# A change to a kernel

A Trainium2 kernel in raw Bass. Each change is traced through the code before it is run; then its result is given, and at the end why.

## The inputs

From the reference program:

~~~python
D_MODEL = 2048
BATCH = 1
SEQ = 256
DEPTH = 2
MIX_WIDTH = D_MODEL
SWA_WIDTH = MIX_WIDTH // 2
DN_WIDTH = MIX_WIDTH - SWA_WIDTH
HEAD_DIM = 64
N_Q_HEADS = SWA_WIDTH // HEAD_DIM
KV_GROUP = 8
N_KV_HEADS = N_Q_HEADS // KV_GROUP
WINDOW = 128
BLOCK = 128
ROPE_THETA = 10000.0
DN_HEAD_DIM = 128
DN_HEADS = DN_WIDTH // DN_HEAD_DIM
CONV_WIDTH = 4
CHUNK = 64
N_EXPERTS = 16
N_GROUPS = 4
EXPERTS_PER_GROUP = N_EXPERTS // N_GROUPS
TOP_K = 2
D_EXPERT = D_MODEL // 4
ALPHA = (2 * DEPTH) ** 0.25
BETA_INIT = (8 * DEPTH) ** -0.25
LN_EPS = 1e-5
RMS_EPS = 1e-6
SWA_KV_DIM = N_KV_HEADS * HEAD_DIM
DN_QKV_DIM = 3 * DN_WIDTH
PROJ_SIZES = (SWA_WIDTH, SWA_KV_DIM, SWA_KV_DIM, DN_QKV_DIM, DN_WIDTH, DN_HEADS, DN_HEADS)
PROJ_DIM = sum(PROJ_SIZES)
kernel_name = "hymba_swa_sink_gdn_grouped_moe_deepnorm"
_drawn_inputs = setup_inputs
def setup_inputs(seed: int = 0) -> dict:
    key = jax.random.key(seed)
    ks = jax.random.split(key, 20)
    f32 = jnp.float32
    def nrm(k, shape, scale):
        return jax.random.normal(k, shape, f32) * scale
    x = nrm(ks[0], (BATCH, SEQ, D_MODEL), 1.0)
    positions = jnp.broadcast_to(jnp.arange(SEQ, dtype=jnp.int32), (BATCH, SEQ))
    w_in = nrm(ks[1], (DEPTH, D_MODEL, PROJ_DIM), D_MODEL ** -0.5)
    attn_sinks = nrm(ks[2], (DEPTH, N_Q_HEADS), 0.5)
    conv_w = nrm(ks[3], (DEPTH, CONV_WIDTH, DN_QKV_DIM), CONV_WIDTH ** -0.5)
    a_log = jnp.log(jax.random.uniform(ks[4], (DEPTH, DN_HEADS), f32, 1.0, 16.0))
    dt = jnp.exp(jax.random.uniform(ks[5], (DEPTH, DN_HEADS), f32, math.log(1e-3), math.log(1e-1)))
    dt_bias = dt + jnp.log(-jnp.expm1(-dt))
    dn_norm_w = 1.0 + nrm(ks[6], (DEPTH, DN_HEAD_DIM), 0.02)
    w_out = nrm(ks[7], (DEPTH, MIX_WIDTH, D_MODEL), MIX_WIDTH ** -0.5 * BETA_INIT)
    ln1_g = 1.0 + nrm(ks[8], (DEPTH, D_MODEL), 0.02)
    ln1_b = nrm(ks[9], (DEPTH, D_MODEL), 0.02)
    router_w = nrm(ks[10], (D_MODEL, N_EXPERTS), D_MODEL ** -0.5)
    router_bias = nrm(ks[11], (N_EXPERTS,), 0.01)
    w_gate = nrm(ks[12], (DEPTH, N_EXPERTS, D_MODEL, D_EXPERT), D_MODEL ** -0.5)
    w_up = nrm(ks[13], (DEPTH, N_EXPERTS, D_MODEL, D_EXPERT), D_MODEL ** -0.5)
    w_down = nrm(ks[14], (DEPTH, N_EXPERTS, D_EXPERT, D_MODEL), D_EXPERT ** -0.5 * BETA_INIT)
    ln2_g = 1.0 + nrm(ks[15], (DEPTH, D_MODEL), 0.02)
    ln2_b = nrm(ks[16], (DEPTH, D_MODEL), 0.02)
    return {"x": x, "positions": positions, "w_in": w_in, "attn_sinks": attn_sinks,
            "conv_w": conv_w, "a_log": a_log, "dt_bias": dt_bias, "dn_norm_w": dn_norm_w,
            "w_out": w_out, "ln1_g": ln1_g, "ln1_b": ln1_b, "router_w": router_w,
            "router_bias": router_bias, "w_gate": w_gate, "w_up": w_up, "w_down": w_down,
            "ln2_g": ln2_g, "ln2_b": ln2_b}
def setup_inputs(seed=0):
    import zlib
    import numpy as np
    out = dict(_drawn_inputs(seed))
    spreads = {}
    factors = {'attn_sinks': 4.108, 'dn_norm_w': 3.969}
    for name, (base, spread) in spreads.items():
        noise = np.random.default_rng([zlib.crc32(name.encode()), seed]).standard_normal(out[name].shape)
        drawn = base * np.exp(spread * noise) if base else spread * noise
        out[name] = jnp.asarray(drawn.astype(out[name].dtype))
    for name, factor in factors.items():
        out[name] = (out[name] * factor).astype(out[name].dtype)
    return out
~~~

## The kernel

This version passes the check below. Parts that the changes do not touch are left out, as marked.

~~~python
from contextlib import ExitStack
import numpy as np
import concourse.bass as bass
from concourse import mybir
F32 = mybir.dt.float32
F32R = mybir.dt.float32r
I32 = mybir.dt.int32
ACT = mybir.ActivationFunctionType
ALU = mybir.AluOpType
AX = mybir.AxisListType
P = 128
WINDOW = 128
HEAD_DIM = 64
# ... lines 14 to 18 left out
RING = 6
# ... lines 20 to 22 left out
        self.sem, self.per = sem, per
    def at(self, turn, n):
        return turn * self.per + n
class Steps:
    def __init__(self, eng, counted, turn):
        self.eng, self.counted, self.turn, self.n = eng, counted, turn, 0
    def do(self, ins):
        self.n += 1
        return ins.then_inc(self.counted.sem, 1)
    def sync(self):
        self.eng.wait_ge(self.counted.sem, self.counted.at(self.turn, self.n))
# ... lines 34 to 36 left out
    def close(self):
        if self.counted.per != self.n:
            raise ValueError(f"{self.counted.sem.name} takes {self.n} steps a turn, not {self.counted.per}")
# ... lines 40 to 44 left out
def trunk(nc, x_in, positions, w_in, attn_sinks, conv_w, a_log, dt_bias, dn_norm_w, w_out, ln1_g, ln1_b,
          router_w, router_bias, w_gate, w_up, w_down, ln2_g, ln2_b, out):
    depth, D, proj_dim = w_in.shape
    T = x_in.shape[1]
    NT = T // P
    KC = D // P
# ... lines 51 to 57 left out
    n_exp = router_w.shape[1]
# ... lines 59 to 62 left out
    TURNS = n_exp + EXTRA
    assert n_exp % 2 == 0 and EXTRA % 2 == 0
    ALPHA = float((2 * depth) ** 0.25)
    HALF = n_dn // 2
    PANEL = 512
    PIECE = 4 * PANEL
# ... lines 69 to 74 left out
    IN_PANELS = [("q", 0), ("q", PANEL), ("kv", off_kv)]
    IN_PANELS += [("dn", off_dn + which * dn_dim + half * PANEL) for half in range(2) for which in range(3)]
    IN_PANELS += [("z", off_z), ("z", off_z + PANEL)]
    N_IN = len(IN_PANELS)
    N_OUT = D // PANEL
    MIX_PIECES = 4 * (N_IN + N_OUT)
    ORDER = [(i, j) for i in range(N_IN) for j in range(4)]
    ORDER += [(i, j) for i in (N_IN, N_IN + 1) for j in range(2)]
    ORDER += [(i, j) for j in (2, 3) for i in (N_IN, N_IN + 1)]
    ORDER += [(i, j) for i in (N_IN + 2, N_IN + 3) for j in range(4)]
    assert len(ORDER) == MIX_PIECES
    SCATTER_BANKS = [4, 5, 6, 7, 1, 3, 4, 1]
    GATHER_BANKS = [2, 3, 0, 1]
    DOWN_ORDER = [1, 2, 3, 0]
    NORM_BANKS = [4, 6, 7, 5]
# ... lines 90 to 95 stand in the diff
    LEVELS = P.bit_length() - 1
    N_FLAGS = 3 * n_exp
    AB_AT, TAPS_AT, COLS_AT = T, T + 64, T + 64 + 12 * n_dn
    assert COLS_AT + 2 * depth * KC <= PANEL
    ctx = ExitStack()
    with ctx:
        def sb(name, shape, dt=F32):
            return ctx.enter_context(nc.sbuf_tensor(name, shape, dt))
        def signal(name, per):
            return Signal(ctx.enter_context(nc.semaphore(name)), per)
        ring = sb("ring", [P, RING, PIECE])
        x_nat = sb("x_nat", [P, NT, D])
        x_t = sb("x_t", [P, KC * T])
# ... lines 109 to 112 left out
        region_a = sb("region_a", [P, 7168])
# ... lines 114 to 127 left out
        y_hi = nc.alloc_sbuf_tensor_at("y_hi", [P, D], F32R, offset=region_a_at + 4 * 1792)
        y_lo = nc.alloc_sbuf_tensor_at("y_lo", [P, D], F32R, offset=region_a_at + 4 * (1792 + D))
        scat_rows = nc.alloc_sbuf_tensor_at("scat_rows", [P, NT * P], F32R,
                                            offset=region_a_at + 4 * (1792 + 2 * D))
        scat = scat_rows[:, :].rearrange("p (t c) -> p t c", t=NT)
        assert 1792 + 2 * D + NT * P <= 6144
        region_b = sb("region_b", [P, 6144])
        qkv_t = region_b[:, :].rearrange("p (f w h t) -> p f w h t", f=2, w=3, h=HALF)
        region_cd = sb("region_cd", [P, 2 * NT * q_dim])
        region_c = region_cd[:, 0:NT * q_dim]
        q_rot = region_c[:, :].rearrange("p (t n) -> p t n", t=NT)
        z_act = q_rot
        region_d = region_cd[:, NT * q_dim:]
        q_t = region_d[:, :].rearrange("p (c t) -> p c t", t=T)
# ... lines 142 to 148 stand in the diff
        k_t = sb("k_t", [P, n_kv, T])
        v_rot = sb("v_rot", [P, 2 * PANEL])
        rot_a = v_rot[:, 0:PANEL]
        rot_b = v_rot[:, PANEL:2 * PANEL]
        conv_sq = sb("conv_sq", [P, 4 * PANEL])
        conv_y = conv_sq[:, 0:2 * PANEL].rearrange("p (a c) -> p a c", a=2)
        square = conv_sq[:, 2 * PANEL:].rearrange("p (a c) -> p a c", a=2)
# ... lines 156 to 161 left out
        pick2 = prob_flat[:, 1024:1024 + 2 * P].rearrange("p (t s) -> p t s", t=NT)
# ... lines 163 to 183 left out
        before = sb("before", [P, EPG, EPG])
# ... lines 185 to 194 left out
        zero = sb("zero", [P, 1])
# ... lines 196 to 221 left out
        mean_var = sb("mean_var", [P, NT, 2])
# ... lines 223 to 244 left out
        bank = [ctx.enter_context(nc.psum_tensor(f"bank{i}", [P, PANEL], F32)) for i in range(8)]
# ... lines 246 to 250 left out
        rope_act = signal("rope_act", 0)
        rope_dve = signal("rope_dve", 0)
        rope_steps = signal("rope_steps", 0)
# ... lines 254 to 259 stand in the diff
        ln1_loaded = signal("ln1_loaded", 32)
        affine_loaded = signal("affine_loaded", 32)
        xt_done = signal("xt_done", 16)
        xt_act = signal("xt_act", 10)
        xt_dve = signal("xt_dve", 6)
        proj_done = signal("proj_done", 2 * (N_IN + N_OUT))
        proj_read = signal("proj_read", N_IN + N_OUT - 2)
# ... lines 267 to 319 left out
        o_ready = signal("o_ready", 2)
# ... lines 321 to 323 left out
        to_done = signal("to_done", 4)
# ... lines 325 to 333 left out
        ln_done = signal("ln_done", 4)
        part_done = signal("part_done", 2)
        part_read = signal("part_read", 2)
        logit_done = signal("logit_done", 1)
# ... lines 338 to 350 left out
        scat_put = signal("scat_put", 8)
        scat_added = signal("scat_added", 8)
        scat_ready = signal("scat_ready", 1)
# ... lines 354 to 357 left out
        down_done = signal("down_done", 4)
        hi_ready = signal("hi_ready", 4)
        y_ready = signal("y_ready", 4)
        stored = signal("stored", 0)
        w_in_v = w_in.rearrange("l (k p) n -> l p k n", p=P)
        w_out_v = w_out.rearrange("l (k p) n -> l p k n", p=P)
        w_gate_v = w_gate.rearrange("l e (p j k) f -> (l e) p j (k f)", p=P, k=4)
        w_up_v = w_up.rearrange("l e (p j k) f -> (l e) p j (k f)", p=P, k=4)
# ... lines 366 to 374 stand in the diff
            s = Steps(pool, pool_steps, 0)
            def select(ap, op, fill, base, pattern):
                s.link(pool.affine_select(out=ap, in_=ap, compare_op=op, fill=fill, base=base,
# ... lines 378 to 386 left out
            pool.sem_inc(consts.sem, 1)
# ... lines 388 to 449 left out
        def _(sp):
            with nc.allow_non_contiguous_dma(reason="256 positions, one for each token's partition"):
                sp.dma_start(pos_i[:, :], positions.rearrange("b (t p) -> p (b t)", p=P)).then_inc(pos_loaded.sem, 16)
            for t in range(NT):
                sp.dma_start(x_nat[:, t, :], x_in[0, t * P:(t + 1) * P, :]).then_inc(x_loaded[t].sem, 16)
            for w, a in enumerate((ln2_g, ln2_b)):
                sp.dma_start(ln2_rows[w * depth * KC:(w + 1) * depth * KC, :], a.rearrange("l (k p) -> (l k) p", p=P))\
# ... lines 457 to 490 stand in the diff
                first = sp.snap(l * (MIX_PIECES - 1) + pairs0 * PAIR_COUNTED) if l else 0
                def row(a):
                    return a[bass.ds(l, 1)].rearrange("a n -> (a n)").partition_broadcast(P)
                for n, (i, j) in enumerate(ORDER):
                    if i < N_IN:
                        kind, c0 = IN_PANELS[i]
                        width = 2 * kv_dim if kind == "kv" else PANEL
                        load(n, first, w_in_v[bass.ds(l, 1), :, 4 * j:4 * j + 4, c0:c0 + width]
# ... lines 499 to 503 left out
                    if (i, j) == (0, 3):
                        sp.wait_ge(layer_open.sem, layer_open.at(l, 4))
                        sp.sem_inc(open_seen.sem, 1)
                        sp.dma_start(w_ab[:, :, :], w_in_v[bass.ds(l, 1), :, :, off_ab - 16:off_ab + 16]
                                     .rearrange("a p k n -> (a p) k n")).then_inc(small_loaded.sem, 16)
                        sp.dma_start(taps_nat[:, :], conv_w[bass.ds(l, 1)].rearrange("a w (c p) -> (a w c) p", p=P))\
                            .then_inc(small_loaded.sem, 16)
                        if l == 0:
                            sp.dma_start(b_rout[:, :], router_bias.partition_broadcast(P)).then_inc(rout_loaded.sem, 16)
                            sp.dma_start(w_rout[:, :, 0:n_exp], router_w.rearrange("(p k) e -> p k e", p=P))\
# ... lines 514 to 525 stand in the diff
                sp.sem_inc(route_seen.sem, 1)
                more = sp.value_load(extra_n[0:1, bass.ds(l, 1)], min_val=0, max_val=EXTRA // 2)
                with sp.If(more > 0):
                    with sp.Fori(0, more) as j:
                        e0 = sp.value_load(extra_e[0:1, bass.ds(j * 2, 1)], min_val=0, max_val=n_exp - 1)
# ... lines 531 to 537 stand in the diff
                for side in range(2):
                    cols = slice(side * D // 2, (side + 1) * D // 2)
                    sp.wait_ge(final_ready.sem, 2 * t + side + 1)
                    sp.dma_start(out[0, t * P:(t + 1) * P, cols], x_nat[:, t, cols]).then_inc(stored.sem, 16)
            sp.wait_ge(stored.sem, 16 * 2 * NT)
        @block.tensor
        def _(pe):
            pe.wait_ge(consts.sem, 1)
            def transposes(g, src, dst):
                for j in range(4):
                    last = pe.transpose(dst[:, j * P:(j + 1) * P], src(j), ident[:, :])
                return last
            def turn_x(g, rnd, dst):
                t, c = g // 4, 4 * (g % 4)
                transposes(g, lambda j: x_nat[:, t, (c + j) * P:(c + j + 1) * P], dst).then_inc(xt_done.sem, 1)
            for l in range(depth):
                pairs0 = pairs1 if l else 0
                uses = pe.snap(l * MIX_USES + pairs0 * 2) if l else 0
                def arrived(n, before_):
                    pe.wait_ge(landed[n % RING].sem, (before_ + (n // RING + 1)) * 16)
# ... lines 558 to 563 left out
                def k_step(i, k, tiles=(0, 1)):
                    kind = IN_PANELS[i][0] if i < N_IN else "out"
                    j, kk = k // 4, k % 4
# ... lines 567 to 583 left out
                    def settle(m):
                        if kk == 0 and owed[0]:
                            m.then_inc(ring_free.sem, owed[0])
                            owed[0] = 0
                    if kind == "dn":
                        for c in range(4):
# ... lines 590 to 595 left out
                            if k == KC - 1 and c == 1:
                                m.then_inc(proj_done.sem, 1)
                    else:
                        lhs = mixT if kind == "out" else xT
                        for t in tiles:
# ... lines 601 to 604 left out
                            if k == KC - 1 and t == 0:
                                m.then_inc(proj_done.sem, 1)
                    if tiles[-1] == 0:
                        return
                    if k == KC - 1:
                        m.then_inc(proj_done.sem, 1)
                        owed[0] += 1
                    elif kk == 3:
                        m.then_inc(ring_free.sem, 1)
                def last_panel():
                    i = N_IN + N_OUT - 1
                    pe.wait_ge(proj_read.sem, proj_read.at(l, i - 3))
                    for t in range(NT):
                        for k in range(KC):
                            j, kk = k // 4, k % 4
# ... lines 620 to 624 left out
                            if t == k == 0:
                                m.then_inc(ring_free.sem, owed[0])
                            if t == 1 and kk == 3 and j < 3:
                                m.then_inc(ring_free.sem, 1)
                        m.then_inc(proj_done.sem, 1)
# ... lines 630 to 677 left out
                for h in range(0, n_q, 2):
# ... lines 679 to 681 left out
                    pair = [(bank[4 + (h + r) % 4], slice(r * HEAD_DIM, (r + 1) * HEAD_DIM)) for r in range(2)]
# ... lines 683 to 697 left out
                def spread_norms(half):
# ... lines 699 to 704 left out
                    for u in range(4):
                        row = slice(32 * u, 32 * u + 1)
# ... lines 707 to 712 left out
                for i in range(n_q // 2 + 1):
# ... lines 714 to 720 left out
                    if i:
# ... lines 722 to 727 left out
                        pair = [(bank[6 + hh // 2 % 2][r * HEAD_DIM:(r + 1) * HEAD_DIM, 0:T], prob_t[:, (hh + r) % 4, :])
# ... lines 729 to 781 left out
                for half in range(2):
# ... lines 783 to 852 left out
                    pe.sem_inc(blocks_seen.sem, 1)
# ... lines 854 to 860 left out
                    pe.sem_inc(blocks_seen.sem, 1)
# ... lines 862 to 893 left out
                    if half == 1:
                        meanwhile(2)
                        pe.wait_ge(o_ready.sem, o_ready.at(l, 2))
# ... lines 897 to 903 left out
                for t in range(NT):
                    for g in range(4 * t, 4 * t + 4):
                        pe.wait_ge(ln_done.sem, ln_done.at(l, g // 2 + 1))
# ... lines 907 to 925 left out
                m.then_inc(logit_done.sem, 1)
# ... lines 927 to 943 left out
                def scatter(i, pieces=range(8)):
                    for n in pieces:
                        t, c = n // 4, n % 4
                        if n >= 6:
                            pe.wait_ge(scat_added.sem, scat_added.at(i + l, 1 if n == 6 else 5))
                        pe.matmul(bank[SCATTER_BANKS[n]][:, :], scat[:, t, :], y_hi[:, c * PANEL:(c + 1) * PANEL],
                                  start=True, stop=False)
                        pe.matmul(bank[SCATTER_BANKS[n]][:, :], scat[:, t, :], y_lo[:, c * PANEL:(c + 1) * PANEL],
                                  start=False, stop=True).then_inc(scat_put.sem, 1)
                pe.wait_ge(pick2_ready.sem, pairs0 + (l + 1))
# ... lines 954 to 965 stand in the diff
                            here(n)
                            here(n + 1)
                            if w == 0:
                                pe.wait_ge(gather_read.sem, gather_read.at(q, j + 1))
                            for kk in range(4):
                                k = 4 * j + kk
                                for e in range(2):
# ... lines 973 to 979 stand in the diff
                            m.then_inc(*((ring_free.sem, 2) if j < 3 else (gateup_done.sem, 1)))
                    pe.wait_ge(scat_ready.sem, q + (l + 1))
                    for t in range(NT):
                        m = pe.transpose(bank[0][:, t * P:(t + 1) * P], pick2[:, t, :], ident[:, :])
                        if t == 0:
                            m.then_inc(ring_free.sem, 2)
                    for t in range(NT):
# ... lines 987 to 999 stand in the diff
                        here(n)
                        here(n + 1)
                        for c in DOWN_ORDER:
                            if f == 0:
                                pe.wait_ge(scat_added.sem, scat_added.at(q + l, c + 1 if c else 7))
# ... lines 1005 to 1011 stand in the diff
                        if f < FC - 1:
                            m.then_inc(ring_free.sem, 2)
                    pe.wait_ge(scat_ready.sem, q + (l + 2))
                    pe.wait_ge(scat_added.sem, scat_added.at(q + l, 8))
                    if not last:
                        pe.wait_ge(pick2_ready.sem, q + (l + 2))
# ... lines 1018 to 1026 stand in the diff
        @block.scalar
        def _(act):
            act.wait_ge(consts.sem, 1)
            def take_x(layer, t):
                for g in (4 * t, 4 * t + 1):
                    act.wait_ge(xt_done.sem, xt_done.at(layer, g + 1))
                    src = bank[XT_BANKS[0][g]]
# ... lines 1034 to 1043 left out
            for t in range(NT):
                act.wait_ge(x_loaded[t].sem, 16)
                act.sem_inc(layer_open.sem, 2)
            for t in range(NT):
                take_x(0, t)
            for l in range(depth):
                s = Steps(act, act_steps, l)
                def read_x(g, rnd, src):
                    t, c = g // 4, 4 * (g % 4)
                    act.wait_ge(xt_done.sem, xt_done.at(l, 8 * rnd + g + 1))
                    act.activation(xT[:, c:c + 4, t * P:(t + 1) * P],
                                   src[:, :].rearrange("p (c t) -> p c t", c=4), ACT.Copy).then_inc(xt_act.sem, 1)
# ... lines 1056 to 1061 left out
                act.activation(ab_part, bank[4][:, 0:T], ACT.Copy).then_inc(ab_part_read.sem, 1)
# ... lines 1063 to 1118 left out
                act.activation(gate_rows_t[:, :], bank[7][:, 0:P], ACT.Copy).then_inc(rows_read.sem, 1)
# ... lines 1120 to 1122 left out
                def silu_z(i):
                    for t in range(NT):
                        act.wait_ge(proj_done.sem, proj_done.at(l, 2 * (9 + i) + t + 1))
# ... lines 1126 to 1133 left out
                for half in range(2):
# ... lines 1135 to 1154 left out
                    for t in range(NT):
                        act.wait_ge(to_done.sem, to_done.at(l, 2 * half + t + 1))
# ... lines 1157 to 1164 left out
                for g in (0, 1, 2, 3, 4, 6):
                    read_x(g, 1, bank[XT_BANKS[1][g]])
                    if g in (3, 6):
                        if g == 6:
                            act.activation(exp_zero[:, :], zero[:, :], ACT.Exp)
                        act.wait_ge(part_done.sem, part_done.at(l, g // 4 + 1))
                        act.activation(logit_part[:, g // 4, :], bank[4][:, g // 4 * P:(g // 4 + 1) * P], ACT.Copy)\
                            .then_inc(part_read.sem, 1)
                act.wait_ge(logit_done.sem, logit_done.at(l, 1))
# ... lines 1174 to 1183 stand in the diff
                m.then_inc(acc_ready.sem, 1)
                pairs0 = pairs1 if l else 0
                def gather_out(n):
                    for b in range(4):
                        act.wait_ge(gather_done.sem, gather_done.at(n, b + 1))
                        act.activation(xg_half[b // 2][:, b % 2 * PANEL:(b % 2 + 1) * PANEL],
                                       bank[GATHER_BANKS[b]][:, :], ACT.Copy).then_inc(gather_read.sem, 1)
                gather_out(pairs0)
                act.wait_ge(moe_open.sem, l + 1)
                pairs1 = act.value_load(pairs[0:1, bass.ds(l + 1, 1)], min_val=n_exp // 2, max_val=depth * TURNS // 2)
                def pair_turn(q, last):
                    act.wait_ge(gateup_done.sem, q * 2 + 1)
                    act.activation(act_n, bank[2][:, :], ACT.Silu).then_inc(silu_ready.sem, 1)
                    act.wait_ge(hidt_done.sem, q + 1)
                    act.activation(hid_t[:, :, :].rearrange("p f s -> p (f s)"), bank[2][:, :], ACT.Copy)\
                        .then_inc(hidt_read.sem, 1)
                    act.wait_ge(scat_put.sem, scat_put.at(q + l, 8))
                    for e in range(2):
                        rows = slice(e * SLOTS, (e + 1) * SLOTS)
                        act.activation(slot_gate[rows, :], bank[0][rows, NT * P + e:NT * P + e + 1], ACT.Copy)
                    act.activation(scat_rows[:, :], bank[0][:, 0:NT * P], ACT.Copy).then_inc(scat_ready.sem, 1)
                    act.wait_ge(scat_ready.sem, q + (l + 2))
                    for n, c in enumerate(DOWN_ORDER):
                        act.wait_ge(down_done.sem, q * 4 + (n + 1))
                        act.activation(y_hi[:, c * PANEL:(c + 1) * PANEL], bank[4 + c][:, :], ACT.Copy,
                                       scale=slot_gate[:, 0:1]).then_inc(hi_ready.sem, 1)
                    if not last:
                        gather_out(q + 1)
                last_pair = act.value_load(last_pairs[0:1, bass.ds(l, 1)], min_val=n_exp // 2 - 1,
# ... lines 1213 to 1229 left out
        def _(dve):
            tt, ts, stt = dve.tensor_tensor, dve.tensor_scalar, dve.scalar_tensor_tensor
            dve.sem_inc(ring_free.sem, 2 * RING)
            dve.wait_ge(consts.sem, 1)
            def take_x(layer, g):
                t, c0 = g // 4, 4 * (g % 4)
                dve.wait_ge(xt_done.sem, xt_done.at(layer, g + 1))
                src = bank[XT_BANKS[0][g]]
# ... lines 1238 to 1248 left out
            for l in range(depth):
                s = Steps(dve, dve_steps, l)
                def read_x(g, rnd, src):
                    t, c = g // 4, 4 * (g % 4)
                    dve.wait_ge(xt_done.sem, xt_done.at(l, 8 * rnd + g + 1))
                    dve.tensor_copy(xT[:, c:c + 4, t * P:(t + 1) * P],
                                    src[:, :].rearrange("p (c t) -> p c t", c=4)).then_inc(xt_dve.sem, 1)
                if l == 0:
# ... lines 1257 to 1263 left out
                    for j, shift in ((1, 0.0), (2, 0.25)):
                        once.link(ts(ang[:, 3], ang[:, 0], 1.0 / (2.0 * np.pi), shift, ALU.mult, ALU.add))
                        once.link(ts(ang[:, 3], ang[:, 3], big, -big, ALU.add, ALU.add))
                        src = ang[:, 0]
                        for part in parts:
                            once.link(stt(out=ang[:, j], in0=ang[:, 3], scalar=-part, in1=src, op0=ALU.mult, op1=ALU.add))
                            src = ang[:, j]
# ... lines 1271 to 1273 left out
                    dve.sem_inc(rope_dve.sem, 1)
# ... lines 1275 to 1286 left out
                def rope(ps, t, heads, out_ap):
# ... lines 1288 to 1291 left out
                    src = ps.rearrange("p (h d) -> p h d", h=2 * heads)
# ... lines 1293 to 1353 left out
                def conv(p):
                    half, w = p // 3, p % 3
                    i = 3 + p
                    for b in range(2):
# ... lines 1358 to 1363 left out
                        for tap in range(4):
                            back = 3 - tap
                            for c in range(2):
                                w_c = taps[:, tap * 3 * n_dn + chunk + c:tap * 3 * n_dn + chunk + c + 1]
                                o = conv_y[:, n % 2, c * T:(c + 1) * T]
                                src = ps[:, c * T:(c + 1) * T]
# ... lines 1370 to 1433 left out
                for half in range(2):
# ... lines 1435 to 1438 left out
                    for t in range(NT):
# ... lines 1440 to 1450 left out
                        kk = bank[6][:, :].rearrange("p (h c) -> p h c", h=HALF)
# ... lines 1452 to 1527 left out
                    tt(o[:, 1], bank[7][:, :].rearrange("p (h c) -> p h c", h=HALF), o[:, 1], ALU.add)\
                        .then_inc(o_ready.sem, 1)
                    dve.wait_ge(o_ready.sem, o_ready.at(l, half + 1))
# ... lines 1531 to 1533 left out
                def add_panel(i, t):
                    dve.wait_ge(proj_done.sem, proj_done.at(l, 2 * (N_IN + i) + t + 1))
                    xs = x_nat[:, t, i * PANEL:(i + 1) * PANEL]
                    s.do(stt(out=xs, in0=xs, scalar=ALPHA, in1=bank[2 * ((N_IN + i) % 2) + t][:, :],
                             op0=ALU.mult, op1=ALU.add))
                def spread_of(n, t):
                    s.sync()
                    s.do(dve.memset(ln_s[:, :, t], 0.0))
                    dve.bn_aggr(mean_var[:, t, :], stats[:, t, :, :]).then_inc(var_ready.sem, 1)
                    dve.wait_ge(var_ready.sem, var_ready.at(l, n + t + 1))
# ... lines 1544 to 1550 stand in the diff
                    for side in range(2):
# ... lines 1552 to 1560 stand in the diff
                        add_panel(i, t)
                    s.sync()
                    dve.sem_inc(proj_read.sem, 1)
                    for t in range(NT):
                        statistics(t, i, x_nat)
                for t in range(NT):
                    add_panel(N_OUT - 1, t)
                    s.sync()
                    statistics(t, N_OUT - 1, x_nat)
                    layer_norm(t)
                dve.sem_inc(proj_read.sem, 1)
# ... lines 1572 to 1637 left out
                dve.sem_inc(moe_open.sem, 1)
# ... lines 1639 to 1656 left out
                dve.sem_inc(route_ready.sem, 1)
                pairs0 = pairs1 if l else 0
                pairs1 = dve.value_load(pairs[0:1, bass.ds(l + 1, 1)], min_val=n_exp // 2, max_val=depth * TURNS // 2)
                n_pairs = dve.value_load(pair_n[0:1, 0:1], min_val=n_exp // 2, max_val=TURNS // 2)
                def add_scattered(i, pieces=range(8)):
                    for n in pieces:
                        t, c = n // 4, n % 4
# ... lines 1664 to 1681 stand in the diff
                    dve.wait_ge(ln_sqrt.sem, ln_sqrt.at(l, 2 + t + 1))
                    s.link(dve.reciprocal(ln_s[:, 1, t:t + 1], ln_s[:, 0, t:t + 1]))
                    ts(ln_s[:, 2, t:t + 1], mean_var[:, t, 0:1], ln_s[:, 1, t:t + 1], -1.0, ALU.mult, ALU.mult)\
                        .then_inc(shift_ready.sem, 1)
                for t in range(NT):
                    add_scattered(pairs1, [4 * t])
# ... lines 1688 to 1690 left out
                    dve.wait_ge(scat_added.sem, scat_added.at(pairs1 + l, 4 * t + 4))
# ... lines 1692 to 1702 left out
            for t in range(NT):
                dve.wait_ge(layer_open.sem, layer_open.at(depth, 2 * t + 2))
                tt(x_nat[:, t, :], x_nat[:, t, :], ln_par[:, 0, :], ALU.mult).then_inc(final_steps.sem, 1)
                dve.wait_ge(final_steps.sem, t + 1)
                for side in range(2):
                    cols = slice(side * D // 2, (side + 1) * D // 2)
                    tt(x_nat[:, t, cols], x_nat[:, t, cols], ln_par[:, 1, cols], ALU.add).then_inc(final_ready.sem, 1)
# ... lines 1710 to 1727 left out
~~~

## The check

Each version is built for the chip and then run in the instruction-level simulator with its race detector on. The run must end, and the outputs must be finite and agree with the reference within bounds. A version can fail by a data race, a semaphore race, a deadlock, NaN or inf, wrong values, a read of memory that it has not written, or a refusal by the build. The simulator fills memory that was never written with NaN and refuses most reads of bytes that still belong to an earlier tile. The race detector takes semaphore waits and drains, with what follows from them, as order. Queue order serves between TensorE's matmuls and transposes, except in the row-tile case below; on another engine it does not order a compute instruction's write after an earlier compute instruction's read, whatever the distance. It also counts as data races, when nothing orders them, two engines on one PSUM bank and 32-partition quadrant, reads included; two matmuls from different row tiles of one tiling mode into one bank and quadrant; and two Pool instructions in which different Q7 cores both read or both write the same 16 partitions, the cores being counted from each operand's start partition. A wait on an engine's compute instruction covers its earlier compute instructions. Most reads of SBUF or PSUM bytes last written under another tensor's name are refused, padding included.

## Change 1, to the kernel above

~~~diff
--- before.py
+++ after.py
@@ -90,6 +90,7 @@
     XT_BANKS = [[0, 2, 5, 6, 1, 3, 4, 7], [2, 3, 6, 7, 0, 1, 2, 3]]
     EXP_SLOTS = 2 * RING
     PAIR_PIECES = 24
+    FIRST = 4
     PAIR_COUNTED = PAIR_PIECES - 2
     assert MIX_PIECES % RING == 0 and PAIR_PIECES == 2 * EXP_SLOTS
     MIX_USES = MIX_PIECES // RING
@@ -142,7 +143,8 @@
         o_nat = region_d[:, :].rearrange("p (t n) -> p t n", t=NT)
         ln_par = region_cd[:, 0:2 * D].rearrange("p (g d) -> p g d", g=2)
         slot_gate = sb("slot_gate", [P, 1])
-        ln_tmp = region_a[:, 0:NT * D].rearrange("p (t d) -> p t d", t=NT)
+        ln_tmp = region_a[:, 0:D]
+        ln1_par = region_a[:, D:3 * D].rearrange("p (g d) -> p g d", g=2)
         gate_col = sb("gate_col", [P, NT, 2])
         k_rot = sb("k_rot", [P, NT, n_kv, 2, HEAD_DIM])
         v_nat = sb("v_nat", [P, NT, n_kv * HEAD_DIM])
@@ -254,6 +256,7 @@
         affine_steps = signal("affine_steps", 2 * NT)
         ring_free = signal("ring_free", 0)
         landed = [signal(f"landed{i}", 0) for i in range(2 * RING)]
+        first_landed = [signal(f"first_landed{i}", 1) for i in range(FIRST)]
         layer_open = signal("layer_open", 4)
         small_loaded = signal("small_loaded", 96)
         taps_done = signal("taps_done", 1)
@@ -366,9 +369,17 @@
         w_down_v = w_down.rearrange("l e (f p) d -> (l e) p f d", p=P)
         def piece(n):
             return ring[:, n % RING, :].rearrange("p (k n) -> p k n", k=4)
-        exp_slot = [ring[:, n, :] for n in range(RING)]
-        exp_slot += [region_b[:, n * PIECE:(n + 1) * PIECE] for n in range(3)]
-        exp_slot += [conv_sq[:, :], x_t[:, 0:PIECE], x_t[:, PIECE:2 * PIECE]]
+        exp_slot = [ring[:, 4, :], ring[:, 5, :], x_t[:, 0:PIECE], x_t[:, PIECE:2 * PIECE]]
+        exp_slot += [region_b[:, n * PIECE:(n + 1) * PIECE] for n in range(3)] + [conv_sq[:, :]]
+        exp_slot += [ring[:, n, :] for n in range(4)]
+        exp_landed = landed[4:] + landed[:4]
+        first_slot = [region_cd[:, n * PIECE:(n + 1) * PIECE] for n in range(2)]
+        first_slot += [region_a[:, 1792 + n * PIECE:1792 + (n + 1) * PIECE] for n in range(2)]
+        def first_home(n):
+            if EXP_SLOTS <= n < EXP_SLOTS + FIRST:
+                return first_slot[n - EXP_SLOTS], first_landed[n - EXP_SLOTS]
+            slot = (n + FIRST) % EXP_SLOTS if n < EXP_SLOTS else n % EXP_SLOTS
+            return exp_slot[slot], exp_landed[slot]
         block = ctx.enter_context(nc.Block())
         @block.gpsimd
         def _(pool):
@@ -457,34 +468,49 @@
                     .then_inc(cols_loaded.sem, 16)
             sp.wait_ge(consts.sem, 1)
             def load(n, counted, src):
-                sp.wait_ge(ring_free.sem, counted + (n + 1 + RING if n >= RING else n + 1 + PAIR_PIECES - PAIR_COUNTED))
+                if n >= RING:
+                    sp.wait_ge(ring_free.sem, counted + (n + 1 + RING))
+                elif l and n < 2:
+                    sp.wait_ge(ring_free.sem, counted + (n + 11))
+                elif l:
+                    sp.wait_ge(down_done.sem, pairs0 * 4)
                 dst = piece(n)
                 if src.shape[-1] != PANEL:
                     dst = dst[:, :, 0:src.shape[-1]]
                 sp.dma_start(dst, src).then_inc(landed[n % RING].sem, 16)
-            def expert_pair(counted, turn, experts, l=None):
+            def expert_piece(n, experts, home):
+                le = experts[n % 2]
+                if n < 16:
+                    w = (w_gate_v, w_up_v)[n // 8]
+                    src = w[bass.ds(le, 1), :, n % 8 // 2, :].rearrange("a p f -> (a p) f")
+                else:
+                    src = w_down_v[bass.ds(le, 1), :, (n - 16) // 2, :].rearrange("a p d -> (a p) d")
+                dst, arrived = home
+                sp.dma_start(dst, src).then_inc(arrived.sem, 16)
+            def first_pair(counted, experts, l):
+                for n in range(4, 9):
+                    sp.wait_ge(ring_free.sem, counted + (n + 4))
+                    expert_piece(n, experts, first_home(n))
+                sp.wait_ge(proj_done.sem, proj_done.at(l, 2 * (N_IN + N_OUT)))
+                expert_piece(9, experts, first_home(9))
+                sp.wait_ge(ln_done.sem, ln_done.at(l, 4))
+                for n in (14, 15):
+                    expert_piece(n, experts, first_home(n))
+                sp.wait_ge(logit_done.sem, logit_done.at(l, 1))
+                for n in (10, 11):
+                    expert_piece(n, experts, first_home(n))
+                for n in range(16, PAIR_PIECES):
+                    sp.wait_ge(ring_free.sem, counted + (n - 3))
+                    expert_piece(n, experts, first_home(n))
+            def expert_pair(counted, turn, experts):
                 for n in range(PAIR_PIECES):
                     if n >= EXP_SLOTS:
                         sp.wait_ge(ring_free.sem, counted + (n + 1))
-                    elif l is None and n < EXP_SLOTS - 2:
+                    elif n < EXP_SLOTS - 2:
                         sp.wait_ge(ring_free.sem, counted + (n + 1 + PAIR_PIECES - PAIR_COUNTED))
-                    elif l is None:
+                    else:
                         sp.wait_ge(down_done.sem, turn * 4)
-                    elif n < RING - 1:
-                        sp.wait_ge(ring_free.sem, counted + (n + 2 + RING))
-                    elif n == RING - 1:
-                        sp.wait_ge(proj_done.sem, proj_done.at(l, 2 * (N_IN + N_OUT)))
-                    elif n == RING:
-                        sp.wait_ge(o_ready.sem, o_ready.at(l, 2))
-                    elif n == EXP_SLOTS - 2:
-                        sp.wait_ge(logit_done.sem, logit_done.at(l, 1))
-                    le = experts[n % 2]
-                    if n < 16:
-                        w = (w_gate_v, w_up_v)[n // 8]
-                        src = w[bass.ds(le, 1), :, n % 8 // 2, :].rearrange("a p f -> (a p) f")
-                    else:
-                        src = w_down_v[bass.ds(le, 1), :, (n - 16) // 2, :].rearrange("a p d -> (a p) d")
-                    sp.dma_start(exp_slot[n % EXP_SLOTS], src).then_inc(landed[n % EXP_SLOTS].sem, 16)
+                    expert_piece(n, experts, (exp_slot[n % EXP_SLOTS], exp_landed[n % EXP_SLOTS]))
             for l in range(depth):
                 pairs0 = sp.value_load(pairs[0:1, bass.ds(l, 1)], min_val=l * n_exp // 2,
                                        max_val=depth * TURNS // 2) if l else 0
@@ -514,12 +540,18 @@
                                 .then_inc(rout_loaded.sem, 16)
                         for dst, src in ((sinks, attn_sinks), (a_log_b, a_log), (dt_b, dt_bias), (dn_w, dn_norm_w)):
                             sp.dma_start(dst[:, :], row(src)).then_inc(small_loaded.sem, 16)
-                    if (i, j) == (N_IN + 2, 0):
-                        sp.wait_ge(to_done.sem, to_done.at(l, 4))
-                        sp.dma_start(ln_par[:, 0, :], row(ln1_g)).then_inc(ln1_loaded.sem, 16)
-                        sp.dma_start(ln_par[:, 1, :], row(ln1_b)).then_inc(ln1_loaded.sem, 16)
+                    if i == N_IN + 3:
+                        early = (l * n_exp, l * n_exp + 1)
+                        if j == 0:
+                            sp.wait_ge(to_done.sem, to_done.at(l, 4))
+                            sp.dma_start(ln1_par[:, 0, :], row(ln1_g)).then_inc(ln1_loaded.sem, 16)
+                            sp.dma_start(ln1_par[:, 1, :], row(ln1_b)).then_inc(ln1_loaded.sem, 16)
+                        elif j == 1:
+                            sp.wait_ge(o_ready.sem, o_ready.at(l, 2))
+                        for m in ((), (0, 1), (2, 3), (12, 13))[j]:
+                            expert_piece(m, early, first_home(m))
                 first_e = first + (MIX_PIECES - 1)
-                expert_pair(first_e, pairs0, (l * n_exp, l * n_exp + 1), l)
+                first_pair(first_e, (l * n_exp, l * n_exp + 1), l)
                 with sp.Fori(1, n_exp // 2) as e:
                     expert_pair(first_e + e * PAIR_COUNTED, pairs0 + e, (l * n_exp + e * 2, l * n_exp + e * 2 + 1))
                 sp.wait_ge(route_ready.sem, l + 1)
@@ -531,7 +563,7 @@
                         e1 = sp.value_load(extra_e[0:1, bass.ds(j * 2 + 1, 1)], min_val=0, max_val=n_exp - 1)
                         expert_pair(first_e + (n_exp // 2 + j) * PAIR_COUNTED, pairs0 + (n_exp // 2 + j),
                                     (l * n_exp + e0, l * n_exp + e1))
-                sp.wait_ge(ln_done.sem, ln_done.at(l, 4))
+                sp.wait_ge(ring_free.sem, first_e + (2 * RING + 14))
                 sp.dma_start(ln_par[:, 0, :], row(ln2_g)).then_inc(affine_loaded.sem, 16)
                 sp.dma_start(ln_par[:, 1, :], row(ln2_b)).then_inc(affine_loaded.sem, 16)
             for t in range(NT):
@@ -954,12 +986,21 @@
                 gather()
                 pe.wait_ge(moe_open.sem, l + 1)
                 pairs1 = pe.value_load(pairs[0:1, bass.ds(l + 1, 1)], min_val=n_exp // 2, max_val=depth * TURNS // 2)
-                def pair_turn(q, last):
-                    uses_e = pe.snap((l + 1) * MIX_USES + q * 2)
-                    uses_o = pe.snap(q * 2)
+                def pair_turn(q, first=False, last=False):
+                    uses_e, uses_o = (l + 1) * MIX_USES + q * 2, q * 2
+                    if l or not first:
+                        uses_e, uses_o = pe.snap(uses_e), pe.snap(uses_o)
+                    def weights(n):
+                        return first_home(n)[0] if first else exp_slot[n % EXP_SLOTS]
                     def here(n):
                         slot, again = n % EXP_SLOTS, n // EXP_SLOTS
-                        pe.wait_ge(landed[slot].sem, ((uses_e if slot < RING else uses_o) + (again + 1)) * 16)
+                        if first and n < EXP_SLOTS:
+                            slot = (n + FIRST) % EXP_SLOTS
+                        if first and EXP_SLOTS <= n < EXP_SLOTS + FIRST:
+                            pe.wait_ge(first_landed[n - EXP_SLOTS].sem, first_landed[n - EXP_SLOTS].at(l, 1) * 16)
+                            pe.sem_inc(exp_landed[slot].sem, 16)
+                        else:
+                            pe.wait_ge(exp_landed[slot].sem, ((uses_o if 2 <= slot < 8 else uses_e) + (again + 1)) * 16)
                     for w in range(2):
                         for j in range(4):
                             n = 8 * w + 2 * j
@@ -973,7 +1014,7 @@
                                     rows = slice(e * SLOTS, (e + 1) * SLOTS)
                                     m = pe.matmul(bank[2 + w][rows, :],
                                                   xg_half[k // 8][:, k % 8 * P + rows.start:k % 8 * P + rows.stop],
-                                                  exp_slot[(n + e) % EXP_SLOTS][:, kk * PANEL:(kk + 1) * PANEL],
+                                                  weights(n + e)[:, kk * PANEL:(kk + 1) * PANEL],
                                                   start=(k == 0), stop=(k == KC - 1))
                                     if k == 0 and w == 1 and e == 0:
                                         m.then_inc(ring_free.sem, 2)
@@ -987,13 +1028,18 @@
                         pe.matmul(bank[0][:, NT * P:NT * P + 2], pick2[:, t, :], gate_col[:, t, :],
                                   start=(t == 0), stop=(t == NT - 1))
                     pe.wait_ge(y_ready.sem, (q + (l + 1)) * 4)
-                    scatter(q, range(5))
+                    if first:
+                        pe.sem_inc(scat_put.sem, 8)
+                    else:
+                        scatter(q, range(5))
                     pe.wait_ge(hid_ready.sem, q + 1)
-                    scatter(q, [5])
+                    if not first:
+                        scatter(q, [5])
                     for f in range(FC):
                         m = pe.transpose(bank[2][:, f * P:(f + 1) * P], hid_n[:, f * P:(f + 1) * P], ident[:, :])
                     m.then_inc(hidt_done.sem, 1)
-                    scatter(q, [6, 7])
+                    if not first:
+                        scatter(q, [6, 7])
                     pe.wait_ge(hidt_read.sem, q + 1)
                     for f in range(FC):
                         n = 16 + 2 * f
@@ -1005,7 +1051,7 @@
                             for e in range(2):
                                 rows = slice(e * SLOTS, (e + 1) * SLOTS)
                                 m = pe.matmul(bank[4 + c][rows, :], hid_t[:, f, rows],
-                                              exp_slot[(n + e) % EXP_SLOTS][:, c * PANEL:(c + 1) * PANEL],
+                                              weights(n + e)[:, c * PANEL:(c + 1) * PANEL],
                                               start=(f == 0), stop=(f == FC - 1))
                             if f == FC - 1:
                                 m.then_inc(down_done.sem, 1)
@@ -1018,9 +1064,10 @@
                         gather()
                 last_pair = pe.value_load(last_pairs[0:1, bass.ds(l, 1)], min_val=n_exp // 2 - 1,
                                           max_val=depth * TURNS // 2)
-                with pe.Fori(pairs0, last_pair) as q:
-                    pair_turn(pe.snap(q * 1), False)
-                pair_turn(last_pair, True)
+                pair_turn(pairs0, first=True)
+                with pe.Fori(pairs0 + 1, last_pair) as q:
+                    pair_turn(pe.snap(q * 1))
+                pair_turn(last_pair, last=True)
                 pe.wait_ge(scat_ready.sem, pairs1 + (l + 1))
                 pe.wait_ge(y_ready.sem, (pairs1 + (l + 1)) * 4)
                 scatter(pairs1)
@@ -1174,10 +1221,8 @@
                 act.activation(r[:, 0].rearrange("p t e -> p (t e)"), bank[5][:, 64:64 + NT * n_exp],
                                ACT.Exp, scale=-1.0)\
                     .then_inc(logit_exp.sem, 1)
-                act.activation(scat_rows[:, :], zero[:, 0:1].to_broadcast([P, NT * P]), ACT.Copy)\
-                    .then_inc(scat_ready.sem, 1)
-                act.activation(y_hi[:, :], zero[:, 0:1].to_broadcast([P, D]), ACT.Copy)
-                act.activation(y_lo[:, :], zero[:, 0:1].to_broadcast([P, D]), ACT.Copy).then_inc(y_ready.sem, 4)
+                act.sem_inc(scat_ready.sem, 1)
+                act.sem_inc(y_ready.sem, 4)
                 for t in range(NT):
                     m = act.activation(acc[:, t, :].rearrange("p (q c) -> p q c", c=KC),
                                        x_nat[:, t, :].rearrange("p (c q) -> p q c", c=KC), ACT.Copy, scale=ALPHA)
@@ -1544,7 +1589,7 @@
                 def layer_norm(t):
                     spread_of(0, t)
                     dve.wait_ge(ln1_loaded.sem, ln1_loaded.at(l, 32))
-                    s.do(stt(out=ln_tmp[:, t, :], in0=x_nat[:, t, :], scalar=mean_var[:, t, 0:1], in1=ln_par[:, 0, :],
+                    s.do(stt(out=ln_tmp, in0=x_nat[:, t, :], scalar=mean_var[:, t, 0:1], in1=ln1_par[:, 0, :],
                              op0=ALU.subtract, op1=ALU.mult))
                     dve.wait_ge(ln_sqrt.sem, ln_sqrt.at(l, t + 1))
                     s.link(dve.reciprocal(ln_s[:, 1, t:t + 1], ln_s[:, 0, t:t + 1]))
@@ -1552,9 +1597,9 @@
                         cols = slice(side * D // 2, (side + 1) * D // 2)
                         half = slice(side * KC // 2, (side + 1) * KC // 2)
                         stt(out=x_nat[:, t, cols].rearrange("p (c q) -> p q c", q=P),
-                            in0=ln_tmp[:, t, :].rearrange("p (q c) -> p q c", c=KC)[:, :, half],
+                            in0=ln_tmp.rearrange("p (q c) -> p q c", c=KC)[:, :, half],
                             scalar=ln_s[:, 1, t:t + 1],
-                            in1=ln_par[:, 1, :].rearrange("p (q c) -> p q c", c=KC)[:, :, half],
+                            in1=ln1_par[:, 1, :].rearrange("p (q c) -> p q c", c=KC)[:, :, half],
                             op0=ALU.mult, op1=ALU.add).then_inc(ln_done.sem, 1)
                 for i in range(N_OUT - 1):
                     for t in range(NT):
@@ -1664,18 +1709,22 @@
                         dve.wait_ge(scat_put.sem, scat_put.at(i + l, n + 1))
                         a = acc[:, t, c * PANEL:(c + 1) * PANEL]
                         tt(a, bank[SCATTER_BANKS[n]][:, :], a, ALU.add).then_inc(scat_added.sem, 1)
-                def pair_turn(pair, q):
+                def pair_turn(pair, q, first=False):
                     dve.wait_ge(gateup_done.sem, q * 2 + 2)
                     dve.wait_ge(silu_ready.sem, q + 1)
                     tt(hid_n, bank[3][:, :], act_n, ALU.mult).then_inc(hid_ready.sem, 1)
-                    add_scattered(q)
+                    if first:
+                        dve.sem_inc(scat_added.sem, 8)
+                    else:
+                        add_scattered(q)
                     pick_pair(pair * 2 + 2).then_inc(pick2_ready.sem, 1)
                     for n, c in enumerate(DOWN_ORDER):
                         dve.wait_ge(hi_ready.sem, q * 4 + (n + 1))
                         cols = slice(c * PANEL, (c + 1) * PANEL)
                         stt(out=y_lo[:, cols], in0=bank[4 + c][:, :], scalar=slot_gate[:, 0:1], in1=y_hi[:, cols],
                             op0=ALU.mult, op1=ALU.subtract).then_inc(y_ready.sem, 1)
-                with dve.Fori(0, n_pairs) as pair:
+                pair_turn(0, pairs0, first=True)
+                with dve.Fori(1, n_pairs) as pair:
                     pair_turn(pair, dve.snap(pairs0 + pair))
                 dve.wait_ge(cols_read.sem, 1)
                 def shift(t):
~~~

### Trace

1. Hunks in order.
 - Constants: `FIRST = 4`.
 - `ln_tmp` shrinks to region_a[0:2048]; `ln1_par` is region_a[2048:6144].
 - Semaphores `first_landed[0..3]` are added.
 - `exp_slot` is reordered (ring4, ring5, x_t0, x_t1, region_b0-2, conv_sq, ring0-3) with `exp_landed` beside it; `first_slot` and `first_home` are added.
 - SP: `load` waits, `expert_piece`, `first_pair`, `expert_pair`; early pieces in panel N_IN+3; a new wait before the ln2 load.
 - PE: `weights`, `here`, a first turn without scatters (`pe.sem_inc(scat_put.sem, 8)`), a peeled loop.
 - ACT: zero fills of scat_rows, y_hi and y_lo become sem_incs.
 - DVE: ln1 operands; the first turn has `dve.sem_inc(scat_added.sem, 8)` in place of `add_scattered(q)`; a peeled loop.

2. Constants. N_IN = 11, N_OUT = 4, MIX_PIECES = 60. A layer makes 59 ring_free releases and a pair makes 22, after 12 initial ones. Within a pair the counts run 2, 4, 6 (w=0), 8 (first w=1 matmul), 10, 12, 14, 16 (pick2 transpose), then 18, 20, 22.

3. Slots. `exp_landed = landed[4:] + landed[:4]` gives slots 0,1 landed4,5, slots 2-7 landed6-11 and slots 8-11 landed0-3. Ring slots keep their own semaphore, and `uses_o if 2 <= slot < 8 else uses_e` agrees. In the first pair, n=0..3 sit in slots 4-7, n=4..7 in ring0-3, n=8,9 in ring4,5, n=10,11 in x_t, n=12..15 in first_slot, n=16..23 in slots 4-11. Slots 0-3 are loaded once, so PE adds the second 16 at n=12..15, after it has waited for n=8..11. The next pair's n=0 waits for first_e+22+3, that is 13 releases, met at 14. That release is a matmul after the sem_inc in PE's program. Counts agree.

4. First-pair releases. Ring0 held mix piece 54, released at first+12+55 = first_e+8; n=4 waits `counted + (n + 4)` = first_e+8. n=8 waits first_e+12, all 59. n=9 (piece 59) waits proj_done. n=16 waits first_e+13, so pieces 0,1 are free; n=23 waits first_e+20, so piece 7 is free. The next layer's n=0,1 (ring0, ring1; pieces 20,21) wait for first+11, met only at the 22nd release; n=2..5 wait for down_done. In a middle pair, n=9 (slot 9, piece 21) waits for all 22, and n=10,11 for down_done. No early overwrite.

5. Can SP block for ever? At (14,0) it waits for to_done 4 after issuing piece 56. Panels 11 and 12 were loaded at ORDER indices 44 to 51, so PE has what precedes those transposes. `first_pair` waits on ln_done and logit_done, neither of which needs a first-pair piece. No cycle appears in the printed lines.

6. region_cd. Pieces 12,13 fill region_cd[0:4096] after to_done 4, the condition under which ln_par was already written whole. The ln2 load waits for first_e+26, 14 releases, which the matmuls on 12,13 meet. Closed.

7. region_a. Pieces 14,15 cover 1792..5888, exactly y_hi plus y_lo. `ln_done.at(l, 4)` covers DVE's reads of ln_tmp and ln1_par. PE reads them under region_a, the name the DMA wrote. ACT writes y_hi only after down_done, later on PE; DVE writes y_lo after hi_ready. The first scatter read comes a turn later, when all three tensors have been written under their own names. Whether an omitted alias (lines 114 to 127) still uses 2048..6144 at to_done cannot be seen.

8. `pe.sem_inc(scat_put.sem, 8)` is a sequencer instruction. The Trainium skill's PSUM page says such an increment can fire before earlier matmuls complete. ACT reads bank 0 after the scat_put wait, so does it see finished data? ACT first does `act.wait_ge(hidt_done.sem, q + 1)`, attached to the last hid transpose, which follows the bank 0 transposes and gate matmul on PE. Matmuls complete in order, so ACT is covered.

9. ACT's sem_incs of scat_ready and y_ready likewise signal no completion. PE's write of bank 0 is covered by `gather_read.at(q, j + 1)` up to 4. Banks 4-7 are first written in the down phase, after hidt_read, an ACT instruction later than the Exp read of bank 5. Closed.

10. What else did `add_scattered(q)` order on DVE? Each of its pieces did `dve.wait_ge(scat_put.sem, scat_put.at(i + l, n + 1))`. Those increments sat on scatter matmuls that PE issues after `pe.transpose(bank[0]..., pick2[:, t, :], ident)` and after the matmul on `pick2[:, t, :]` and `gate_col[:, t, :]`. So the wait also told DVE that PE had finished reading pick2 before `pick_pair(pair * 2 + 2)` replaced it.

11. The first turn now, l=0, q=0. DVE waits for gateup_done 2 and silu_ready 1, issues hid_n, runs sem_inc, then `pick_pair(2).then_inc(pick2_ready.sem, 1)`. On PE, gateup_done 2 is attached to the last up matmul (w=1, j=3); the pick2 transposes and the gate matmul come after it. Silu depends on gateup_done 1, earlier still. Does anything carry PE's later reads back to DVE? The next printed DVE wait is hi_ready, after pick_pair. PE's sem_inc of scat_put is no longer awaited by DVE in this turn, and hidt_done goes to ACT only.

12. So DVE's write of the next pair's pick2 is unordered with PE's reads of the current one. The body of pick_pair is left out, but it is called with an expert index alone, so a per-turn wait is unlikely inside it. That it writes pick2 follows from its pick2_ready increment, which PE awaits before `gather()`.

13. Later turns: the loop's `add_scattered(q)` is back and awaits scat_put of that turn, so only the first pair of each layer is exposed. Totals stay level: scat_added and scat_put gain 8 and y_ready gains 4, as before.

14. Weighing. Slot, landed and ring_free arithmetic holds, and the reuse of region_a is covered by ln_done and down_done as far as printed. The fault met first is the missing order between PE's transposes and gate matmul reading pick2 and DVE's `pick_pair` overwriting it in the first turn. A detector working from waits should flag it whatever the timing; overwritten picks could also give wrong values. The reserve is a wait hidden in pick_pair. The forecast is a data race.

Verdict before the run: it fails with a data race (chance of passing: 14 in 100).

### Result

The version failed with a data race.

~~~text
RaceCondition: Single-core race (core 0)
WRITE(gate_col) without proper synchronization with prior op READ(gate_col) which is PE instruction #1782, but this WRITE is only synchronized with PE instructions through #1779.
Prior Instruction I-3583 :  PE Matmult out=[dt.float32@bank0_set+256:[[512, 128], [1, 2]]] in=[dt.float32@gate_col_set:[[4, 128], [1, 2]], dt.float32@prob_t_set+1024:[[1536, 128], [1, 128]]] start_tensor_calc=True stop_tensor_calc=False tile_size=(128, 128) tile_position=(0, 0) 
Current Instruction I-8555 : DVE TensorCopy out=[dt.float32@gate_col_set:[[4, 128], [1, 4]]] in=[dt.float32@gate_of_set+2:[[52, 128], [26, 2], [1, 2]]] 
~~~

## Trying a fix

Steps 10 to 12 found it. PE #1782 is the first turn's `t == 0` gate matmul reading `gate_col`; DVE's wait reaches only #1779, before it. The overwriting TensorCopy likely sits in `pick_pair`. That turn needs a completion wait before `pick_pair`; `hidt_done` supplies one.

~~~diff
--- before.py
+++ after.py
@@ -1715,4 +1715,5 @@
                     tt(hid_n, bank[3][:, :], act_n, ALU.mult).then_inc(hid_ready.sem, 1)
                     if first:
+                        dve.wait_ge(hidt_done.sem, q + 1)
                         dve.sem_inc(scat_added.sem, 8)
                     else:
~~~

The last hid transpose carries `hidt_done` and follows every `pick2` transpose and gate matmul, so waiting for `q + 1` orders both `pick2` and `gate_col` reads before `pick_pair`. PE needs `hid_ready` first, which DVE has already issued, and asks for `scat_added` only later, so no cycle appears. No count or space changes. The remaining risk is a second fault in the new slot reuse or in left-out aliases of `region_a`. Chance of passing: 77 in 100.

The patched version passed the check.

The run confirms that the `hidt_done` wait closes this race; the patched version was not run on a chip. The patch cures the fault and gives up the overlap of the first turn's `pick_pair` with the hid transposes. A completion increment on the last gate matmul, awaited by DVE, could bind less. That the TensorCopy sits in `pick_pair` is a guess at left-out lines.

## Why change 1 failed

The deciding rule is in the Trainium skill's overview: the engines run independently and only semaphores order them. Before the change each `scat_put` wait inside `add_scattered(q)` protected these reads, since the scatter matmuls that raised it came after them on PE. `dve.sem_inc(scat_added.sem, 8)` keeps the count but waits for nothing. A chip is exposed too, since DVE could replace the gates before PE reads them.

The trace in hindsight. The forecast was right. Steps 10 and 11 decided it: in the first turn the dropped `add_scattered(q)` had carried the only printed wait from PE's late reads to `pick_pair`. Step 10 already lists `gate_col` beside pick2. One detail is false: step 4 gives first+11 for both n=0 and n=1 of the next layer, while `counted + (n + 11)` makes n=1 wait for first+12; the 22nd release meets both, so its conclusion stands. Step 12 rested on the left-out body of `pick_pair`; if the reported TensorCopy sits there, the failing run settles that no wait ahead of it covers the `gate_col` read. Step 7's doubt about omitted aliases of region_a is answered as far as the simulator goes by the patched version, which keeps that layout and passes.

To carry over. When a first turn skips an accumulation step, list every wait inside the removed call and ask which later read or write, on that engine or on one that it signals, leaned on it. A bare increment that keeps the count level replaces none of that order.
